# A change to a kernel

A Trainium2 kernel in raw Bass. Each change is traced through the code before it is run; then its result is given, and at the end why.

## The inputs

From the reference program:

~~~python
D_MODEL = 1024
BATCH = 1
SEQ = 2048
DEPTH = 1
DEC_BATCH = 8
DEC_SEQ = 8
PAST_LEN = 8192
PAGE_SIZE = 128
N_HEADS = 8
N_KV_HEADS = 2
HEAD_DIM = 64
GQA_GROUP = N_HEADS // N_KV_HEADS
N_IDX_HEADS = 8
D_IDX = 64
TOPK_MAX = 256
HGRN_HEADS = 4
HGRN_DK = 128
HGRN_DV = 128
HGRN_CHUNK = 64
NUM_BUCKETS = 32
MAX_EXACT = 16
MAX_DISTANCE = 128
ATTN_WIDTH = N_HEADS * HEAD_DIM
HGRN_WIDTH = HGRN_HEADS * HGRN_DV
MIX_WIDTH = ATTN_WIDTH + HGRN_WIDTH
D_FF = 4 * D_MODEL
QUERY_BLOCK = 128
EPS = 1e-6
kernel_name = "hymba_dsa_hgrn2_sandwich_step"
_drawn_inputs = setup_inputs
def setup_inputs(seed: int = 0) -> dict:
    key = jax.random.key(seed)
    ks = jax.random.split(key, 24)
    n_pages = PAST_LEN // PAGE_SIZE
    used = DEC_BATCH * n_pages
    n_phys = used + max(1, used // 4)
    proj = sum(_split_sizes())
    def nrm(k, shape, scale=1.0):
        return jax.random.normal(k, shape, dtype=jnp.float32) * scale
    def gain(k, shape):
        return 1.0 + nrm(k, shape, 0.02)
    page_table = jax.random.permutation(ks[0], n_phys)[:used].reshape(DEC_BATCH, n_pages).astype(jnp.int32)
    return {
        "x_prompt": nrm(ks[1], (BATCH, SEQ, D_MODEL)),
        "x_sample": nrm(ks[2], (DEC_BATCH, DEC_SEQ, D_MODEL)),
        "cache_k": nrm(ks[3], (DEPTH, n_phys, PAGE_SIZE, N_KV_HEADS, HEAD_DIM)),
        "cache_v": nrm(ks[4], (DEPTH, n_phys, PAGE_SIZE, N_KV_HEADS, HEAD_DIM)),
        "cache_idx_k": nrm(ks[5], (DEPTH, n_phys, PAGE_SIZE, D_IDX)),
        "state_hgrn": nrm(ks[6], (DEPTH, DEC_BATCH, HGRN_HEADS, HGRN_DK, HGRN_DV), 0.5),
        "page_table": page_table,
        "rel_bias": nrm(ks[7], (NUM_BUCKETS, N_HEADS), 0.5),
        "hgrn_lb_logits": nrm(ks[8], (DEPTH + 1, HGRN_HEADS * HGRN_DK)),
        "norm_pre_mix": gain(ks[9], (DEPTH, D_MODEL)),
        "norm_post_mix": gain(ks[10], (DEPTH, D_MODEL)),
        "norm_pre_mlp": gain(ks[11], (DEPTH, D_MODEL)),
        "norm_post_mlp": gain(ks[12], (DEPTH, D_MODEL)),
        "w_in": nrm(ks[13], (DEPTH, D_MODEL, proj), D_MODEL ** -0.5),
        "w_out": nrm(ks[14], (DEPTH, MIX_WIDTH, D_MODEL), MIX_WIDTH ** -0.5),
        "hgrn_out_norm": gain(ks[15], (DEPTH, HGRN_WIDTH)),
        "w_up": nrm(ks[16], (DEPTH, D_MODEL, D_FF), D_MODEL ** -0.5),
        "w_down": nrm(ks[17], (DEPTH, D_FF, D_MODEL), D_FF ** -0.5),
    }
def setup_inputs(seed=0):
    import zlib
    import numpy as np
    out = dict(_drawn_inputs(seed))
    spreads = {}
    factors = {'norm_post_mix': 10.737,
     'norm_pre_mlp': 37.81,
     'norm_post_mlp': 61.421,
     'hgrn_out_norm': 10.901,
     'rel_bias': 3.639,
     'cache_k': 3.232}
    for name, (base, spread) in spreads.items():
        noise = np.random.default_rng([zlib.crc32(name.encode()), seed]).standard_normal(out[name].shape)
        drawn = base * np.exp(spread * noise) if base else spread * noise
        out[name] = __import__('jax').numpy.asarray(drawn.astype(out[name].dtype))
    for name, factor in factors.items():
        out[name] = (out[name] * factor).astype(out[name].dtype)
    return out
~~~

## The kernel

This version passes the check below. Parts that the changes do not touch are left out, as marked.

~~~python
import math
from contextlib import ExitStack
import numpy as np
import concourse.bass as bass
from concourse import mybir
F32 = mybir.dt.float32
F32R = mybir.dt.float32r
BF16 = mybir.dt.bfloat16
I32 = mybir.dt.int32
ALU = mybir.AluOpType
ACT = mybir.ActivationFunctionType
AX = mybir.AxisListType
D = 1024
T = 2048
NS, TS = 8, 8
TA = T + NS * TS
P = 128
KD = D // P
HEADS, KVH, DH = 8, 2, 64
GROUP = HEADS // KVH
IH, DI = 8, 64
RH, DK = 4, 128
# ... lines 23 to 33 left out
SKEW = 3 * P
LEVELS = 7
LEAST_K = 1e-37
ST = 512
NST = T // ST
class Chain:
    def __init__(self, eng, sem, base=0):
        self.eng, self.sem, self.base, self.n = eng, sem, base, 0
    def __call__(self, ins):
        self.n += 1
        ins.then_inc(self.sem, 1)
        self.eng.wait_ge(self.sem, self.base + self.n)
def memory(nc, ctx):
    def sb(name, shape, dt=F32):
        return ctx.enter_context(nc.sbuf_tensor(name, shape, dt))
    def ps(name, shape, dt=F32):
        return ctx.enter_context(nc.psum_tensor(name, shape, dt))
    def sem(name):
        return nc.alloc_semaphore(name)
# ... lines 53 to 56 left out
def projections(nc, io, sc):
    RAW = 3
    CW = 2 * ST
    KV = 328
    SR = NS * TS
# ... lines 62 to 67 left out
    with ExitStack() as ctx:
        sb, ps, sem = memory(nc, ctx)
        raw = sb("w_in_raw", [P, RAW, CW])
        w2 = sb("w_in_parts", [P, 2, 2, CW], F32R)
        xt, xs = sb("x_sb", [P, 4, D]), sb("x_sample_sb", [SR, D])
        aT, aT_s = sb("hT", [P, 2, 2, KD, ST], F32R), sb("hT_sample", [P, KD, 2, SR], F32R)
# ... lines 74 to 80 stand in the diff
        qst = sb("q_stage", [P, 4, ST])
        kvst = sb("kv_stage", [P, 4, 392])
        vst = sb("v_stage", [P, 4, ST])
        ex = sb("exp_neg", [P, 4, ST])
        fw = sb("forget", [P, 2, ST])
        rst = sb("r_stage", [P, 4, ST])
        kst, bst = sb("k_stage", [P, 2, ST]), sb("b_stage", [P, 2, ST])
        gst, exg = sb("g_stage", [P, 4, ST]), sb("exp_neg_g", [P, 4, ST])
        ghb = sb("gain_hgrn", [P, ST])
# ... lines 90 to 96 left out
        ident_in, gain_in, const_rdy, fold_in = sem("a_ident"), sem("a_gain"), sem("a_const"), sem("a_fold")
# ... lines 98 to 101 left out
        sq_done, rs_done, rs_in = sem("a_sq"), sem("a_rs"), sem("a_rsin")
# ... lines 103 to 106 left out
        expg_done, g_rdy, exr_done, r_rdy = sem("a_expg"), sem("a_grdy"), sem("a_exr"), sem("a_rrdy")
        f_rdy, ln_done, k_rdy, b_rdy = sem("a_f"), sem("a_ln"), sem("a_krdy"), sem("a_brdy")
# ... lines 109 to 115 stand in the diff
        q_s_rdy, exr_s, rq_s_rdy, r_s_rdy, qi_s_rdy, v_s_rdy = (sem(f"a_s_{n}") for n in ("q", "exr", "rq", "r", "qi", "v"))
        LOADS_OF = {"kv": 2, "q": 4}
# ... lines 118 to 134 left out
        def flat(a):
            return a.rearrange("p c t -> p (c t)")
        with nc.Block() as block:
# ... lines 138 to 260 left out
            def _(act):
# ... lines 262 to 285 left out
                def leave(i, kind, n):
# ... lines 287 to 296 left out
                    elif kind in ("q", "qi"):
                        act.wait_ge(q_out[n], 32 * i + (16 if kind == "qi" else 0))
                        act.activation(qst[:, n, :], z, ACT.Copy, scale=0.125).then_inc(freed_by[kind], 1)
                    elif kind == "rq":
                        act.wait_ge(f_rdy, 4 * i + n + 1)
                        act.activation(ex[:, n, :], z, ACT.Exp, scale=-1.0).then_inc(exr_done, 1)
# ... lines 303 to 313 left out
                def sample(p):
# ... lines 315 to 321 left out
                    if p == 9:
                        act.wait_ge(sT_ps, KINDS.index("rg") + 1)
                        act.activation(exg_s, acc[0:SR, bank_s("rg"), :], ACT.Exp, scale=-1.0).then_inc(expg_s, 1)
                    if p == 12:
                        sample_rows("rf")
                    if p == 14:
                        act.activation(flat(ex_f[:, :, :]), turned_rows("rf"), ACT.Exp, scale=-1.0).then_inc(exf_s, 1)
                    if p == 16:
                        sample_rows("q")
                    if p == 17:
                        act.wait_ge(f_s_rdy, 2)
                        act.activation(lf_s[:, :, :], f_s[:, :, :], ACT.Ln).then_inc(ln_s, 1)
                    if p == 18:
                        act.activation(flat(qst_s[:, :, :]), turned_rows("q"), ACT.Copy, scale=0.125).then_inc(q_s_rdy, 1)
                    if p == 20:
                        sample_rows("rq")
                    if p == 22:
                        z = turned_rows("rq")
                        act.activation(flat(ex_r[:, :, :]), z, ACT.Exp, scale=-1.0).then_inc(exr_s, 1)
                        act.activation(flat(rst_s[:, :, :]), z, ACT.Copy).then_inc(rq_s_rdy, 1)
                    if p == 24:
                        sample_rows("qi")
                    if p == 26:
                        act.activation(flat(qist_s[:, :, :]), turned_rows("qi"), ACT.Copy, scale=0.125).then_inc(qi_s_rdy, 1)
# ... lines 346 to 351 stand in the diff
                hi(1)
                act.wait_ge(gain_in, 16)
                for k in range(KD):
                    turned_high(0, k, k)
                for i in range(NST):
                    for p in range(PER):
# ... lines 358 to 363 left out
                            for n in range(3):
                                leave(i, kind, n)
# ... lines 366 to 371 stand in the diff
                        if p % 4 == 3 and kind != "kv":
                            leave(i, kind, 3)
                        if (i, p) == (0, 0):
                            act.wait_ge(lb_exp, 1)
                            act.activation(lbt[:, 0:2, :], lbt[:, 0:2, :], ACT.Exp).then_inc(lb_exp, 1)
# ... lines 377 to 380 left out
                        if i == END - 1 and p == 10:
                            act.wait_ge(xs_in, 16)
                            act.activation(junk[0:SR, :], xs[:, :], ACT.Square, accum_out=stat_s[:, 0:1]).then_inc(sq_s, 1)
                            act.wait_ge(sq_s, 1)
                        if i == END - 1 and p == 14:
                            act.wait_ge(rs_s_in, 1)
                            act.activation(stat_s[:, 2:3], stat_s[:, 1:2], ACT.Ln).then_inc(rs_s, 1)
                            act.wait_ge(rs_s, 1)
                            act.activation(stat_s[:, 3:4], stat_s[:, 2:3], ACT.Exp, scale=-0.5).then_inc(rs_s, 1)
                        if i == END - 1 and p == 19:
                            act.wait_ge(turned_s, KD)
                            for k in range(KD):
                                act.activation(aT_s[:, k, 0, :], acc[:, 7, k * SR:(k + 1) * SR], ACT.Copy, scale=gain[:, k:k + 1]).then_inc(hs_hi, 1)
# ... lines 394 to 396 left out
            def _(dve):
# ... lines 398 to 412 left out
                def rows(i):
                    dve.wait_ge(rs_done, 2 * i + 2)
# ... lines 415 to 428 left out
                def leave(i, kind, n):
                    wait_unit(dve, i, kind, n)
                    z = acc[:, bank(i, kind, n), :]
                    if kind == "kv":
# ... lines 433 to 435 left out
                        dve.sem_inc(kv_rdy, 1)
                    else:
                        dve.wait_ge(expg_done, 4 * i + n + 1)
                        dve.wait_ge(g_out[n], 16 * i)
                        dve.tensor_tensor(gst[:, n, :], z, ghb[:, :], ALU.mult).then_inc(g_mul, 1)
# ... lines 441 to 449 left out
                def forget(i, c):
                    e = ex[:, c, :]
                    dve.wait_ge(exf_done, 4 * i + c + 1)
# ... lines 453 to 461 stand in the diff
                    dve.tensor_tensor_scan(bst[:, c % 2, :], smask[:, :], fw[:, 1, :], 0.0, ALU.mult, ALU.add).then_inc(b_rdy, 1)
                def query(i, c):
# ... lines 464 to 468 left out
                def sample_keys_turned():
                    dve.wait_ge(kT_s_ps, 1)
                    dve.tensor_copy(flat(kTs_s[:, :, :]), acc[:, 6, 0:2 * SR]).then_inc(kT_s_rdy, 1)
                def sample(p):
                    if p == 4:
                        dve.wait_ge(sT_ps, 1)
                        keys_values(kvst_s, acc[0:SR, bank_s("kv"), :])
                        dve.sem_inc(kv_s_rdy, 1)
                    if p == 10:
                        dve.wait_ge(expg_s, 1)
                        dve.tensor_tensor(gst_s, acc[0:SR, bank_s("rg"), :], ghb[0:SR, :], ALU.mult).then_inc(g_mul_s, 1)
                    if p == 15:
                        dve.wait_ge(exf_s, 1)
                        one_over(ex_f[:, :, :])
                        scale, shift = (lbt[:, n, :].rearrange("p (c o) -> p c o", o=1).to_broadcast([P, RH, SR]) for n in (3, 2))
                        dve.tensor_tensor(f_s[:, :, :], ex_f[:, :, :], scale, ALU.mult).then_inc(f_s_rdy, 1)
# ... lines 485 to 488 left out
                    if p == 17:
                        dve.wait_ge(ln_s, 1)
                        dve.tensor_tensor_scan(flat(bst_s[:, :, :]), flat(smask_s[:, :, :]), flat(lf_s[:, :, :]), 0.0,
# ... lines 492 to 497 left out
                    if p == 25:
# ... lines 499 to 504 stand in the diff
                lo(1)
                dve.wait_ge(gain_in, 16)
# ... lines 507 to 512 stand in the diff
                dve.sem_inc(lb_exp, 1)
                for i in range(NST):
                    for p in range(PER):
# ... lines 516 to 526 left out
                        if (i, p) == (0, 0):
                            dve.wait_ge(lb_exp, 2)
# ... lines 529 to 564 left out
            def _(pe):
# ... lines 566 to 612 left out
                for i in range(NST):
                    h = aT[:, i % 2, :, :, :]
                    for p in range(PER):
# ... lines 616 to 620 left out
                        for n in range(4):
# ... lines 622 to 626 left out
                            for k2 in range(2):
                                k = 2 * kk + k2
                                first, last = k == 0, k == KD - 1
# ... lines 630 to 678 left out
def recurrence_prompt(nc, io, sc, gidx, gkv, ahead):
    NCH = T // P
    ORDER = [6, 5, 0, 1, 2, 3, 4]
    SLOTS = LEVELS - 1
    SUBS = 2 * (LEVELS - 1)
    with ExitStack() as ctx:
        sb, ps, sem = memory(nc, ctx)
# ... lines 686 to 693 stand in the diff
        X = sb("level_factors", [P, LEVELS, RH * P])
        eb = sb("exp_b", [P, 2, RH, P])
        qe = sb("q_exp_b", [P, 2, RH, P])
        kd = sb("k_decayed", [P, RH, P])
        kdn = sb("k_decayed_rows", [P, RH, P])
        AT = sb("pair_weights", [P, 2, RH, P])
# ... lines 700 to 702 left out
        st = sb("head_stats", [P, 4, RH])
        lv = ps("levels", [P, 4, RH * P])
        pT, pO, pS = ps("kd_T", [P, RH * P]), ps("o", [P, 2, RH * P]), ps("s_new", [P, RH * P])
        const_rdy = sem("r_const")
        in_rdy = [sem(f"r_in{b}") for b in range(2)]
# ... lines 708 to 722 stand in the diff
            with eng.Fori(1, NCH // 2 - 1) as j:
                for par in range(2):
                    body(2 * j + par, j, par)
            for par in range(2):
                body(NCH - 2 + par, NCH // 2 - 1, par)
        def is_last(g):
            return isinstance(g, int) and g == NCH - 1
        def slot_of(n):
            return max(n - 1, 0)
        def halves(a, l):
            m = 1 << l
            v = a.rearrange("p (n w) -> p n w", w=2 * m)
            return v[:, :, 0:m], v[:, :, m:2 * m], v[:, :, m - 1:m]
        def flat(a):
            return a.rearrange("p h t -> p (h t)")
        with nc.Block() as block:
# ... lines 739 to 745 stand in the diff
                                     sc[src][:, :, bass.ds(g * P, P)].rearrange("h p t -> p h t")).then_inc(in_rdy[par], 16)
                    sp.dma_start(vt[:, par, :, :].rearrange("p h v -> p (h v)"),
                                 sc["ri"][bass.ds(g * P, P), :]).then_inc(in_rdy[par], 16)
# ... lines 749 to 751 left out
                def store(g, par):
                    sp.wait_ge(done, g + 1)
                    sp.sem_inc(spare, 1)
                    sp.dma_start(sc["mix"][bass.ds(g * P, P), 512:1024],
# ... lines 756 to 772 left out
                with sp.Fori(0, NCH // 2 - 1) as j:
                    for par in range(2):
                        sp.wait_ge(s_done, 2 * j + par + 1)
                        sp.sem_inc(spare, 1)
# ... lines 777 to 781 left out
                for b in range(2):
                    sp.wait_ge(mix_out[b], 16 * (NCH // 2 + b))
                sp.wait_ge(s_rdy, NCH)
                sp.dma_start(io["state_prompt"].rearrange("o b h d v -> d (o b h) v"), S[:, :, :]).then_inc(st_out, 16)
                sp.wait_ge(st_out, 16)
            @block.gpsimd
            def _(pool):
# ... lines 789 to 794 left out
                def body(g, j, par):
                    pool.wait_ge(in_rdy[par], 64 * j + 64)
                    pool.wait_ge(bk_rdy, g + 1)
                    pool.sem_inc(spare, 1)
                    for n in range(1, LEVELS):
                        l = ORDER[n]
                        m = 1 << l
                        pool.wait_ge(exp_done, LEVELS * g + (n - 1 if n >= 3 else 0))
                        of, os, _ = halves(dif[:, n % 2, :], l)
# ... lines 804 to 806 left out
                        pool.tensor_tensor(of, ref, kf, ALU.subtract).then_inc(sub_done, 1)
# ... lines 808 to 811 left out
            def _(act):
# ... lines 813 to 815 left out
                def squares(g, par):
                    act.wait_ge(o_done, g + 1)
                    for h in range(RH):
                        act.activation(junk[:, :], pO[:, par, h * P:(h + 1) * P], ACT.Square,
                                       accum_out=st[:, 0, h:h + 1]).then_inc(sq_done, 1)
                        act.wait_ge(sq_done, RH * g + h + 1)
# ... lines 822 to 835 stand in the diff
                    act.activation(eb[:, par, :, :], bt[:, par, :, :], ACT.Exp).then_inc(eb_done, 1)
                    act.wait_ge(bk_rdy, g + 1)
                    if not first:
                        act.wait_ge(lv_done, SLOTS * (g - 1) + 1)
                    H = P // 2
                    for h in range(RH):
                        act.activation(X[:, ORDER[0], h * P:h * P + H], bk[:, par, h, 0:H], ACT.Exp, bias=bt[:, par, h, H - 1:H], scale=-1.0)
                        i = act.activation(X[:, ORDER[0], h * P + H:(h + 1) * P], bt[:, par, h, H:P], ACT.Exp, bias=mid[:, par, h:h + 1])
                    i.then_inc(exp_done, 1)
                    for n in range(1, LEVELS):
                        act.wait_ge(sub_done, SUBS * g + 2 * n)
# ... lines 847 to 871 stand in the diff
                pages, odd, base = (ahead[n] for n in ("pages", "odd_half", "base"))
                dve.wait_ge(x_pages, 32)
# ... lines 874 to 876 left out
                for c in range(8):
                    dve.tensor_scalar(gidx[:, :, c], base[:, 0, :], float(c), None, ALU.add).then_inc(x_idx, 1)
# ... lines 879 to 885 stand in the diff
                    dve.wait_ge(s_done, g + 1)
                    for h in range(RH):
                        i = dve.scalar_tensor_tensor(S[:, h, :], S[:, h, :], eb[:, par, h, P - 1:P], pS[:, h * P:(h + 1) * P],
                                                     ALU.mult, ALU.add)
                    i.then_inc(s_rdy, 1)
# ... lines 891 to 920 stand in the diff
                    q = qt[:, par, :, :]
                    def pick(slot):
# ... lines 923 to 930 stand in the diff
                        dve.wait_ge(o_done, g - 1)
                    dve.tensor_tensor(qe[:, par, :, :], q, eb[:, par, :, :], ALU.mult).then_inc(qe_rdy, 1)
                    for n in range(LEVELS):
                        dve.wait_ge(exp_done, LEVELS * g + n + 1)
                        _, x, _ = halves(X[:, ORDER[n], :], ORDER[n])
                        _, qs, _ = halves(flat(q), ORDER[n])
# ... lines 937 to 939 left out
                        if n == 3 and not first:
                            add_state(g - 1, 1 - par)
# ... lines 942 to 964 stand in the diff
                        if not (isinstance(g, int) and g == 0 and slot < 4):
                            pe.wait_ge(cp_done, SLOTS * g + slot - 3)
                        return lv[:, (slot + 2 * par) % 4, :]
                    o = bank_free(0)
                    for h in range(RH):
                        pe.matmul(o[:, h * P:(h + 1) * P], kt[:, par, h, :], qt[:, par, h, :], start=True, stop=True, skip_group_check=True)
                    for n in range(2):
                        m = 1 << ORDER[n]
                        pe.wait_ge(x_rdy, LEVELS * g + n + 1)
                        for h in range(RH):
                            for s in range(h * P, (h + 1) * P, 2 * m):
                                r = s - h * P
                                mm = pe.matmul(o[r:r + m, s + m:s + 2 * m], X[:, ORDER[n], s:s + m], X[:, ORDER[n], s + m:s + 2 * m],
                                               start=True, stop=True, skip_group_check=True)
                    mm.then_inc(lv_done, 1)
                    for slot in range(1, SLOTS):
                        o = bank_free(slot)
                        pe.wait_ge(x_rdy, LEVELS * g + slot + 2)
# ... lines 983 to 986 left out
                    pe.wait_ge(kd_rdy, g + 1)
                    pe.wait_ge(kdn_rdy, g)
                    for h in range(RH):
                        mm = pe.transpose(pT[:, h * P:(h + 1) * P], kd[:, h, :], ident[:, :])
                    mm.then_inc(kdT_done, 1)
                    pe.wait_ge(qe_rdy, g + 1)
# ... lines 993 to 995 left out
                    pe.wait_ge(cp_done, SLOTS * g + SLOTS)
# ... lines 997 to 1001 left out
                    pe.wait_ge(kdn_rdy, g + 1)
# ... lines 1003 to 1025 left out
def attention(nc, io, sc):
    with ExitStack() as ctx:
        sb, _, _ = memory(nc, ctx)
# ... lines 1029 to 1049 left out
        with ExitStack() as pctx:
            score = memory(nc, pctx)[0]("score", [P, SOFF[NT]])
            with ExitStack() as sctx:
                sb = memory(nc, sctx)[0]
                score_s = sb("scoreS", [P, NEWC])
                first = {n: sb(n, shape, dt) for n, shape, dt in (
# ... lines 1056 to 1070 left out
def score_prompt_and_search_sample(nc, io, sc, score, score_s, keep, first):
# ... lines 1072 to 1074 left out
    with ExitStack() as ctx:
        sb, ps, sem = memory(nc, ctx)
# ... lines 1077 to 1080 left out
        later = first["later"]
        dots = ps("dots", [P, DB, 2 * ST])
        pc, bt = ps("folded_counts", [P, ST])[:, 0:1], ps("bias_turned", [P, ST])[:, 0:SKEW]
# ... lines 1084 to 1095 left out
        fold, fold2, biti, bitn = (first[n] for n in ("fold", "fold_twice", "bits", "bits_negated"))
# ... lines 1097 to 1227 left out
def mark_prompt_and_recur_sample(nc, io, sc, score, keep, entry):
    LV = 3
# ... lines 1230 to 1233 left out
    with ExitStack() as ctx:
        sb, ps, sem = memory(nc, ctx)
# ... lines 1236 to 1247 left out
        later = sb("laterC", [P, P], I32)
        const_rdy, chain, side_rdy, F_rdy, bad_rdy = (sem("b_" + n) for n in ("const", "chain", "side", "F", "bad"))
# ... lines 1250 to 1252 left out
        ident, lmask, ind = sb("identS", [P, P]), sb("level_masksS", [P, LEVELS + 1, P], I32), sb("seq_of", [NQ, NS])
        S0 = sb("states", [P, NS * RH, P])
        eb, qe, kd = (sb(n, [P, RH, NQ]) for n in ("s_exp_b", "s_q_exp_b", "s_kd"))
        X = sb("s_factors", [P, LV, RH * NQ])
        AT, kdn, Vm = sb("s_pairs", [NQ, RH, NQ]), sb("s_kd_rows", [NQ, RH, P]), sb("v_by_seq", [NQ, NS, RH * P])
        oT, junk, mxs, st = sb("s_oT", [P, RH * NQ]), sb("s_junk", [NQ, P]), sb("s_mix", [NQ, RH * P]), sb("s_st", [NQ, 4, RH])
        lv, pK, pO, pR = ps("s_lv", [P, LV + 1, ST]), ps("s_pK", [NQ, ST]), ps("s_pO", [P, ST]), ps("s_pR", [NQ, ST])
# ... lines 1260 to 1264 left out
        filled, v_rdy, kdn_rdy, oT_rdy = sem("s_filled"), sem("s_v_by_seq"), sem("s_kdn"), sem("s_oTr")
        LOADED = 16 * 8
        TILES = SEARCHED[1:] + SEARCHED[:1]
        with nc.Block() as block:
# ... lines 1269 to 1361 left out
            def _(dve):
# ... lines 1363 to 1369 left out
                def recurrence():
# ... lines 1371 to 1395 left out
                    for slot in range(LV + 1):
                        dve.copy_predicated(AT[:, :, :], lmask[0:NQ, slot:slot + 1, 0:NQ].to_broadcast([NQ, RH, NQ]),
                                            lv[0:NQ, slot, 0:RH * NQ].rearrange("p (h t) -> p h t", h=RH)).then_inc(pick, 1)
                        dve.wait_ge(pick, slot + 1)
                    yield 8
                    dve.wait_ge(a_st, 9)
                    link(dve.tensor_scalar(st[:, 1, :], st[:, 0, :], 1.0 / DK, EPS, ALU.mult, ALU.add))
# ... lines 1403 to 1407 left out
                    yield 10
                    dve.wait_ge(a_st, 11)
# ... lines 1410 to 1417 stand in the diff
                    dve.sem_inc(d_st, 99 - link.n)
                    for n in range(4, 2 * RH):
# ... lines 1420 to 1426 left out
                link = Chain(dve, chain)
# ... lines 1428 to 1437 left out
                dve.sem_inc(F_rdy, 1)
                sample_until(-1)
                dve.wait_ge(const_rdy, 16)
# ... lines 1441 to 1443 left out
                dve.sem_inc(early_rdy, 1)
# ... lines 1445 to 1491 left out
def attend_prompt(nc, io, sc, E, entry):
    PAIRS = [(i, n) for i in range(NT) for n in range(KVH)]
    UNITS = [(i, GROUP * n + g) for i, n in PAIRS for g in range(GROUP)]
    with ExitStack() as ctx:
        sb, ps, sem = memory(nc, ctx)
# ... lines 1497 to 1500 left out
        bias = sb("bias_parts", [P, 2, HEADS, 2 * P], F32R)
        near, V, k_first, ident, fold = (entry[n] for n in ("near", "v", "k", "ident", "fold"))
        ET = sb("probs_T", [P, 3, 2, ST], F32R)
        OT = sb("attn_T", [P, 2, ST])
        least = sb("least_so_far", [P, 2, 4])
# ... lines 1506 to 1512 left out
        k_rdy = sem("p_k")
# ... lines 1514 to 1529 left out
        def beside(p, n):
            if p == 0:
                return range(0)
            have, of = first_step[p] - first_step[p - 1], first_chunk[p + 1] - first_chunk[p]
# ... lines 1534 to 1839 left out
NQ = NS * TS
# ... lines 1841 to 1850 left out
        sb, ps, sem = memory(nc, ctx)
# ... lines 1852 to 2014 left out
def mark_sample(nc, io, score, bad, keep):
    NX, Y = NR // 2, 4
    NG = NX // Y
    with ExitStack() as ctx:
        sb, ps, sem = memory(nc, ctx)
# ... lines 2020 to 2022 left out
        before, own = sb("y_before", [P, NG, P]), sb("y_own", [P, 2, Y * P])
# ... lines 2024 to 2026 left out
        fold, back, backb = sb("y_fold", [P, P]), sb("y_back", [P, P]), sb("y_back_bf", [P, P], BF16)
# ... lines 2028 to 2031 left out
        ld, d_cnt, folded, chain, F_rdy, side_rdy = (sem("y_" + n) for n in ("ld", "dc", "fo", "ch", "F", "side"))
# ... lines 2033 to 2111 left out
def attend_sample_and_search_prompt(nc, io, sc, bad, gkv, score, keep):
# ... lines 2113 to 2117 left out
    with ExitStack() as ctx:
        sb, ps, sem = memory(nc, ctx)
# ... lines 2120 to 2124 left out
        K, V = sb("k_rows", [P, KB, RC * P]), sb("v_rowsS", [P, VB, RC * P])
# ... lines 2126 to 2137 left out
        o_done, o_rdy, out, chain = sem("z_o"), sem("z_or"), sem("z_out"), sem("z_chain")
# ... lines 2139 to 2160 left out
        def first(phase):
# ... lines 2162 to 2170 left out
        with nc.Block() as block:
# ... lines 2172 to 2321 left out
            def _(act):
                def counts():
                    for r in range(ROUNDS):
                        for m, i in enumerate(AT_):
# ... lines 2326 to 2331 left out
                            act.activation(ja[:, n % 2, 0:WIDTH[i]], score[:, SOFF[i]:SOFF[i + 1]], ACT.Sign,
                                           bias=cf[:, c:c + 1], accum_out=cnt[:, c:c + 1]).then_inc(a_cnt, 1)
# ... lines 2334 to 2456 left out
SR = NS * TS
HALVES, QUADS = 2, KD // 2
ORDER_OF_PRODUCTS = ("P1", "P2", "P6", "P5", "P7", "P3", "P4")
NPROD = len(ORDER_OF_PRODUCTS)
# ... lines 2461 to 2471 left out
def output_and_mlp(nc, io, sc):
    TILES = NT + 1
    LOAD = 3
    SAMPLE = 0
    RAW, SLOTS, AHEAD, UP_BANKS = 12, NPROD, 5, 8
# ... lines 2477 to 2487 left out
    ORDER = (P6, P7, P4, P1, P5, P2, P3)
# ... lines 2489 to 2492 left out
    SAMPLE_FROM, SAMPLE_TO, NPIECE = 2, 3 * 2 * ROWS_OF, 64
# ... lines 2494 to 2498 left out
    with ExitStack() as ctx:
        _, _, sem = memory(nc, ctx)
# ... lines 2501 to 2503 left out
        with ExitStack() as world:
# ... lines 2505 to 2514 left out
            gain, ident, st = sb("gain_pre_mlp", [P, KD]), sb("identO", [P, P]), sb("stats_out", [P, 4, 2 * TILES])
# ... lines 2516 to 2527 left out
        with ExitStack() as world:
# ... lines 2529 to 2543 left out
            fold = sb("foldD", [P, SR])
# ... lines 2545 to 2547 left out
        mix_in, x_in = ([sem(f"o_{n}{b}") for b in range(LOAD)] for n in ("mix", "x"))
# ... lines 2549 to 2570 left out
        flat = lambda a: a.rearrange("b s d -> (b s) d")
# ... lines 2572 to 2604 left out
        def sample_pieces(s):
            x, of = s - SAMPLE_FROM, SAMPLE_TO - SAMPLE_FROM
# ... lines 2607 to 2626 left out
        def tokens_of(row):
            if row == "sample":
                return slice(T, TA)
            r, second = row
            t = (8 * (r // 4) + 4 * second + r % 4) * P
            return slice(t, t + P)
        def rows_of(row):
            if row == "sample":
                return SR, zb[0:SR, :]
            r, second = row
# ... lines 2637 to 3396 left out
_SCRATCH = {"qT": (4, P, TA), "qiT": (4, P, TA), "rqT": (RH, P, TA), "rkT": (RH, P, TA), "rbT": (RH, P, TA),
            "ri": (TA, 512), "rg": (TA, 512), "wi": (TA, IH), "kT": (P, TA), "kiT": (P, TA), "mix": (TA, D), "skew": (HEADS, P, SKEW),
            "x1": (TA, D), "hT_s": (P, KD * NS * TS), "xc": (2, 7, P, 4, 512), "hs": (7, 8, P, 16, 128),
            "ws": (16, 4, P, 512), "wt": (4, 16, P, 512)}
def constants():
    t, s = np.arange(P)[:, None], np.arange(P)[None, :]
    n = np.maximum(255 - np.arange(SKEW), 0)
    nf = np.maximum(n, 1).astype(np.float32)
    large = MAX_EXACT + (np.log(nf / np.float32(MAX_EXACT)) / np.float32(math.log(MAX_DIST / MAX_EXACT))
                         * np.float32(BUCKETS - MAX_EXACT)).astype(np.int32)
# ... lines 3407 to 3412 stand in the diff
    wide = lambda a: np.ascontiguousarray(np.broadcast_to(a, (P, len(a))))
    scan = np.ones((P, ST), np.float32)
    scan[:, ::P] = 0.0
    scan_s = np.ones((P, NS * TS), np.float32)
    scan_s[:, ::TS] = 0.0
    a, b = np.arange(P)[:, None], np.arange(P)[None, :]
    row = np.arange(P)
    r2, hq, q = row // 64, row % 64, row % TS
    push = np.zeros((P, 2, NS, HQ), np.float32)
# ... lines 3422 to 3425 left out
    new = np.arange(TS)
    sample = {
        "seq_of": (np.arange(NQ)[:, None] // TS == np.arange(NS)[None, :]).astype(np.float32),
        "odd_half": np.stack([(row % 2) * 8, (row % 2) * 4], 1).astype(np.float32),
        "same_query": ((r2[:, None, None] == np.arange(2)[None, :, None])
                       & (q[:, None, None] == new[None, None, :])).astype(np.float32),
        "unseen_new": ((r2[:, None] == 0) | (new[None, :] > q[:, None])).astype(np.int32),
        "fold": (a % 64 == b % 64).astype(np.float32), "fold_twice": 2.0 * (a % 64 == b % 64).astype(np.float32),
        "minus_other_half": -((a == b + 64) & (b < 64)).astype(np.float32),
        "push_rows": push.reshape(P, -1)}
    return {**sample, "ident": np.eye(P, dtype=np.float32), "least_count": wide(np.array(least, np.float32)),
# ... lines 3437 to 3443 stand in the diff
        for n in ("k", "v"):
            io[f"{n}_{g}"] = io[f"{n}_{g}"].rearrange("o b t n d -> (o b t) (n d)")
# ... lines 3446 to 3448 left out
    io = views(io)
# ... lines 3450 to 3452 left out
def kernel(**inputs):
# ... lines 3454 to 3459 left out
    io = {n: nc.dram_tensor("in_" + n, a.shape, mybir.dt.from_np(a.dtype), kind="ExternalInput").ap() for n, a in arrays.items()}
    for n, shape in _OUTS:
        io[n] = nc.dram_tensor("out_" + n, shape, F32, kind="ExternalOutput").ap()
    sc = {n: nc.dram_tensor("scratch_" + n, shape, F32).ap() for n, shape in _SCRATCH.items()}
    sc["bad"] = nc.dram_tensor("scratch_bad", (P, OFF[NT]), BF16).ap()
# ... lines 3465 to 3467 left out
~~~

## The check

Each version is built for the chip and then run in the instruction-level simulator with its race detector on. The run must end, and the outputs must be finite and agree with the reference within bounds. A version can fail by a data race, a semaphore race, a deadlock, NaN or inf, wrong values, a read of memory that it has not written, or a refusal by the build. The simulator fills memory that was never written with NaN and refuses most reads of bytes that still belong to an earlier tile.

## Change 1, to the kernel above

~~~diff
--- before.py
+++ after.py
@@ -74,7 +74,7 @@
         ident = sb("identA", [P, P])
         gain = sb("gain_pre_mix", [P, KD])
         lbl, lbt = sb("lb_logits", [P, 2, RH]), sb("lb_work", [P, 4, RH])
-        fold = sb("foldA", [P, SR])
+        fold, one = sb("foldA", [P, SR]), sb("oneA", [P, 1])
         smask, smask_s = sb("scan_mask", [P, ST]), sb("scan_mask_sample", [P, RH, SR])
         stat, stat_s = sb("row_stats", [P, 4, 4]), sb("row_stats_sample", [SR, 4])
         junk = sb("squares_in", [P, D], BF16)
@@ -109,7 +109,7 @@
         kT_ps, kT_rdy, kT_out = sem("a_kTps"), sem("a_kTrdy"), [sem(f"a_kTout{j}") for j in range(2)]
         q_out, kv_out, v_out, g_out, r_out = ([sem(f"a_{n}out{t}") for t in range(4)] for n in ("q", "kv", "v", "g", "r"))
         k_out, b_out = ([sem(f"a_{n}out{b}") for b in range(2)] for n in "kb")
-        chain, lb_exp = sem("a_chain"), sem("a_lbexp")
+        chain, lb_exp, one_rdy = sem("a_chain"), sem("a_lbexp"), sem("a_one")
         s_done, zrow_rdy, sT_ps, s_out = sem("a_s_done"), sem("a_s_rows"), sem("a_s_T"), sem("a_s_out")
         kv_s_rdy, kT_s_ps, kT_s_rdy, expg_s, g_mul_s, g_s_rdy = (sem(f"a_s_{n}") for n in ("kv", "kTps", "kT", "expg", "gmul", "g"))
         exf_s, f_s_rdy, k_s_rdy, ln_s, b_s_rdy = (sem(f"a_s_{n}") for n in ("exf", "f", "k", "ln", "b"))
@@ -346,6 +346,7 @@
                     if p == 27:
                         act.wait_ge(sT_ps, NK)
                         act.activation(vst_s, acc[0:SR, bank_s("ri"), :], ACT.Copy).then_inc(v_s_rdy, 1)
+                act.wait_ge(one_rdy, 1)
                 squares(0)
                 roots(0)
                 hi(0)
@@ -366,6 +367,8 @@
                         if 12 <= p < 20 and p % 2:
                             c = (p - 13) // 2
                             act.wait_ge(f_rdy, 4 * i + c + 1)
+                            act.wait_ge(k_out[c % 2], 16 * (2 * i + c // 2))
+                            act.activation(kst[:, c % 2, :], fw[:, 0, :], ACT.Relu, bias=one[:, 0:1], scale=-1.0).then_inc(k_rdy, 1)
                             act.wait_ge(b_rdy, 4 * i + c)
                             act.activation(fw[:, 1, :], fw[:, 0, :], ACT.Ln).then_inc(ln_done, 1)
                         hi(PER * i + p + 2)
@@ -453,9 +456,6 @@
                     one_over(e)
                     dve.wait_ge(ln_done, 4 * i + c)
                     dve.tensor_scalar(fw[:, 0, :], e, lbt[:, 3, c:c + 1], lbt[:, 2, c:c + 1], ALU.mult, ALU.add).then_inc(f_rdy, 1)
-                    dve.wait_ge(f_rdy, 4 * i + c + 1)
-                    dve.wait_ge(k_out[c % 2], 16 * (2 * i + c // 2))
-                    dve.tensor_scalar(kst[:, c % 2, :], fw[:, 0, :], -1.0, 1.0, ALU.mult, ALU.add).then_inc(k_rdy, 1)
                 def decay(i, c):
                     dve.wait_ge(ln_done, 4 * i + c + 1)
                     dve.wait_ge(b_out[c % 2], 16 * (2 * i + c // 2))
@@ -499,6 +499,7 @@
                         dve.wait_ge(g_mul_s, 1)
                         one_over(exg_s)
                         dve.tensor_tensor(gst_s, gst_s, exg_s, ALU.mult).then_inc(g_s_rdy, 1)
+                dve.memset(one[:, :], 1.0).then_inc(one_rdy, 1)
                 mean(0)
                 rows(0)
                 lo(0)
@@ -507,6 +508,7 @@
                 for k in range(KD):
                     turned_low(0, k, k)
                 dve.wait_ge(const_rdy, 16 * (3 + RH))
+                link(dve.tensor_scalar(ghb[:, :], ghb[:, :], -0.5, None, ALU.mult))
                 link(dve.tensor_tensor(lbt[:, 2, :], lbl[:, 0, :], lbl[:, 1, :], ALU.max))
                 link(dve.tensor_tensor(lbt[:, 0, :], lbl[:, 0, :], lbt[:, 2, :], ALU.subtract))
                 link(dve.tensor_tensor(lbt[:, 1, :], lbl[:, 1, :], lbt[:, 2, :], ALU.subtract))
@@ -686,8 +688,9 @@
         qt, kt, bt = (sb(n, [P, 2, RH, P]) for n in ("r_q", "r_k", "r_b"))
         vt, gt = sb("r_v", [P, 2, RH, P]), sb("r_g", [P, 2, RH, P])
         ident = sb("identR", [P, P])
-        lmask = sb("level_masks", [P, SLOTS, P], I32)
-        kc, lk = sb("k_clamped", [P, RH, P]), sb("log_k", [P, RH, P])
+        joined = sb("level_mask_joined", [P, 1, P], I32)
+        second = sb("level_masks_second", [P, SLOTS - 1, RH * P // 2], I32)
+        lk, least = sb("log_k", [P, RH, P]), sb("least_k", [P, 1])
         bk = sb("b_less_log_k", [P, 2, RH, P])
         mid = sb("minus_b_mid", [P, 2, RH])
         dif = sb("less_ref", [P, 2, RH * P])
@@ -708,15 +711,14 @@
         gate_rdy = [sem(f"r_gate{b}") for b in range(2)]
         mix_out = [sem(f"r_mix{b}") for b in range(2)]
         sub_done, exp_done, eb_done = sem("r_sub"), sem("r_exp"), sem("r_eb")
-        kc_rdy, lk_rdy, bk_rdy, decay_rdy = sem("r_kc"), sem("r_lk"), sem("r_bk"), sem("r_decay")
+        least_rdy, lk_rdy, bk_rdy, kd_rdy = sem("r_least"), sem("r_lk"), sem("r_bk"), sem("r_kd")
         x_rdy, lv_done, cp_done = sem("r_x"), sem("r_lv"), sem("r_cp")
-        qe_rdy, kd_rdy, kdT_done, kdn_rdy = sem("r_qe"), sem("r_kd"), sem("r_kdT"), sem("r_kdn")
+        qe_rdy, kdT_done, kdn_rdy = sem("r_qe"), sem("r_kdT"), sem("r_kdn")
         o_done, s_done, s_rdy, sq_done = sem("r_o"), sem("r_s"), sem("r_srdy"), sem("r_sq")
         ms_rdy, rs_done, mix_rdy, done = sem("r_ms"), sem("r_rs"), sem("r_mixr"), sem("r_done")
-        chain, spare, st_out = sem("r_chain"), sem("r_spare"), sem("r_stout")
+        vy_rdy, root_rdy, spare, st_out = sem("r_vy"), sem("r_root"), sem("r_spare"), sem("r_stout")
         x_zero, x_pages, x_base, x_idx, x_ld, x_rows = (sem("r_x_" + n) for n in ("zero", "pages", "base", "idx", "ld", "rows"))
         qb, wd, kn = (ahead[n] for n in ("qi_blocks", "wi_rows", "ki_new"))
-        CHAIN = 4
         def chunks(eng, body):
             for par in range(2):
                 body(par, 0, par)
@@ -739,7 +741,8 @@
             @block.sync
             def _(sp):
                 sp.dma_start(ident[:, :], io["ident"]).then_inc(const_rdy, 16)
-                sp.dma_start(lmask[:, :, :], io["levels_joined"]).then_inc(const_rdy, 16)
+                sp.dma_start(joined[:, :, :], io["levels_joined"]).then_inc(const_rdy, 16)
+                sp.dma_start(second[:, :, :], io["levels_second"]).then_inc(const_rdy, 16)
                 def load(g, par):
                     for dst, src in ((bt, "rbT"), (qt, "rqT"), (kt, "rkT")):
                         sp.dma_start(dst[:, par, :, :],
@@ -822,14 +825,19 @@
                 def roots(g):
                     act.wait_ge(ms_rdy, g + 1)
                     act.activation(st[:, 2, :], st[:, 1, :], ACT.Ln).then_inc(rs_done, 1)
-                    act.wait_ge(rs_done, 2 * g + 1)
+                    act.wait_ge(rs_done, 3 * g + 1)
                     act.activation(st[:, 3, :], st[:, 2, :], ACT.Exp, scale=-0.5).then_inc(rs_done, 1)
-                def log_k(g):
-                    act.wait_ge(kc_rdy, g + 1)
+                    act.wait_ge(rs_done, 3 * g + 2)
+                    act.activation(st[:, 2, :], st[:, 3, :], ACT.Square).then_inc(rs_done, 1)
+                def log_k(g, j, par):
+                    act.wait_ge(in_rdy[par], 64 * j + 64)
                     act.wait_ge(bk_rdy, g)
-                    act.activation(lk[:, :, :], kc[:, :, :], ACT.Ln).then_inc(lk_rdy, 1)
+                    act.sem_inc(spare, 1)
+                    act.activation(lk[:, :, :], kt[:, par, :, :], ACT.Ln, bias=least[:, 0:1]).then_inc(lk_rdy, 1)
                 def body(g, j, par):
                     first = isinstance(g, int) and g == 0
+                    def decayed(h):
+                        return act.activation(kd[:, h, :], bk[:, par, h, :], ACT.Exp, bias=bt[:, par, h, P - 1:P], scale=-1.0)
                     act.wait_ge(in_rdy[par], 64 * j + 64)
                     if not (isinstance(g, int) and g < 2):
                         act.wait_ge(s_rdy, g - 1)
@@ -847,25 +855,30 @@
                         if not first:
                             act.wait_ge(lv_done, SLOTS * (g - 1) + slot_of(n) + 1)
                         act.activation(X[:, ORDER[n], :], dif[:, n % 2, :], ACT.Exp).then_inc(exp_done, 1)
+                        if n == 1:
+                            act.wait_ge(kdT_done, g)
+                            decayed(0)
+                            decayed(1)
+                        if n == 2:
+                            decayed(2)
+                            decayed(3).then_inc(kd_rdy, 1)
                         if n == 3 and not first:
                             squares(g - 1, 1 - par)
-                    act.wait_ge(kdT_done, g)
-                    for h in range(RH):
-                        i = act.activation(kd[:, h, :], bt[:, par, h, :], ACT.Exp, bias=bt[:, par, h, P - 1:P], scale=-1.0)
-                    i.then_inc(decay_rdy, 1)
-                    if not is_last(g):
-                        log_k(g + 1)
+                        if n == 4 and not is_last(g):
+                            log_k(g + 1, j + par, 1 - par)
                     if not first:
                         act.wait_ge(s_done, g)
                         roots(g - 1)
                     act.wait_ge(kdT_done, g + 1)
                     act.activation(kdn[:, :, :].rearrange("p h t -> p (h t)"), pT[:, :], ACT.Copy).then_inc(kdn_rdy, 1)
-                log_k(0)
+                act.wait_ge(least_rdy, 1)
+                log_k(0, 0, 0)
                 chunks(act, body)
                 squares(NCH - 1, 1)
                 roots(NCH - 1)
             @block.vector
             def _(dve):
+                dve.memset(least[:, :], LEAST_K).then_inc(least_rdy, 1)
                 dve.memset(AT[:, :, :, :], 0.0).then_inc(spare, 1)
                 dve.memset(S[:, :, :], 0.0).then_inc(spare, 1)
                 dve.wait_ge(spare, 2)
@@ -879,7 +892,7 @@
                 for c in range(4):
                     dve.tensor_scalar(gkv[:, :, c], base[:, 1, :], float(c), None, ALU.add).then_inc(x_idx, 1)
                 dve.wait_ge(x_idx, 12)
-                dve.wait_ge(const_rdy, 32)
+                dve.wait_ge(const_rdy, 48)
                 dve.sem_inc(mix_out[1], 16)
                 def add_state(g, par):
                     dve.wait_ge(o_done, g + 1)
@@ -891,30 +904,30 @@
                 def mean(g):
                     dve.wait_ge(sq_done, RH * g + RH)
                     dve.tensor_scalar(st[:, 1, :], st[:, 0, :], 1.0 / DK, EPS, ALU.mult, ALU.add).then_inc(ms_rdy, 1)
-                def tail(g, j, par):
-                    link = Chain(dve, chain, CHAIN * g)
-                    dve.wait_ge(rs_done, 2 * g + 2)
-                    y, v, a = st[:, 3, :], st[:, 1, :], st[:, 2, :]
-                    link(dve.tensor_tensor(a, y, y, ALU.mult))
-                    link(dve.tensor_tensor(a, a, v, ALU.mult))
-                    link(dve.tensor_scalar(a, a, -0.5, 1.5, ALU.mult, ALU.add))
-                    link(dve.tensor_tensor(y, y, a, ALU.mult))
+                def root_one(g):
+                    dve.wait_ge(rs_done, 3 * g + 3)
+                    dve.sem_inc(spare, 1)
+                    dve.tensor_tensor(st[:, 2, :], st[:, 2, :], st[:, 1, :], ALU.mult).then_inc(vy_rdy, 1)
+                def root_two(g):
+                    dve.wait_ge(vy_rdy, g + 1)
+                    dve.sem_inc(spare, 1)
+                    dve.scalar_tensor_tensor(st[:, 3, :], st[:, 2, :], -3.0, st[:, 3, :], ALU.add, ALU.mult).then_inc(root_rdy, 1)
+                def mix(g, j, par):
+                    dve.wait_ge(root_rdy, g + 1)
                     dve.wait_ge(gate_rdy[par], 16 * j + 16)
                     dve.wait_ge(mix_out[par], 16 * (j + par))
+                    dve.sem_inc(spare, 1)
                     for h in range(RH):
                         dve.scalar_tensor_tensor(mx[:, par, h, :], pO[:, par, h * P:(h + 1) * P], st[:, 3, h:h + 1],
                                                  gt[:, par, h, :], ALU.mult, ALU.mult).then_inc(mix_rdy, 1)
                     dve.wait_ge(mix_rdy, RH * g + RH)
                     dve.sem_inc(done, 1)
-                    assert link.n == CHAIN
-                def clamp_k(g, j, par):
+                def middle(g, j, par):
                     dve.wait_ge(in_rdy[par], 64 * j + 64)
-                    dve.wait_ge(lk_rdy, g)
-                    dve.sem_inc(spare, 1)
                     dve.tensor_scalar(mid[:, par, :], bt[:, par, :, P // 2 - 1], -1.0, None, ALU.mult).then_inc(spare, 1)
-                    dve.tensor_scalar(kc[:, :, :], kt[:, par, :, :], LEAST_K, None, ALU.max).then_inc(kc_rdy, 1)
                 def less_log_k(g, par):
                     dve.wait_ge(lk_rdy, g + 1)
+                    dve.sem_inc(spare, 1)
                     dve.tensor_tensor(bk[:, par, :, :], bt[:, par, :, :], lk[:, :, :], ALU.subtract).then_inc(bk_rdy, 1)
                 def body(g, j, par):
                     first = isinstance(g, int) and g == 0
@@ -923,8 +936,15 @@
                         dve.wait_ge(lv_done, SLOTS * g + slot + 1)
                         dve.wait_ge(cp_done, SLOTS * g + slot)
                         dve.sem_inc(spare, 1)
-                        dve.copy_predicated(AT[:, par, :, :], lmask[:, slot:slot + 1, :].to_broadcast([P, RH, P]),
-                                            lv[:, (slot + 2 * par) % 4, :].rearrange("p (h t) -> p h t", h=RH)).then_inc(cp_done, 1)
+                        level = lv[:, (slot + 2 * par) % 4, :]
+                        if slot == 0:
+                            dve.copy_predicated(AT[:, par, :, :], joined[:, :, :].to_broadcast([P, RH, P]),
+                                                level.rearrange("p (h t) -> p h t", h=RH)).then_inc(cp_done, 1)
+                        else:
+                            l = ORDER[slot + 1]
+                            _, out, _ = halves(flat(AT[:, par, :, :]), l)
+                            _, of, _ = halves(level, l)
+                            dve.copy_predicated(out, second[:, slot - 1, :].rearrange("p (n m) -> p n m", m=1 << l), of).then_inc(cp_done, 1)
                     dve.wait_ge(eb_done, g + 1)
                     dve.wait_ge(in_rdy[par], 64 * j + 64)
                     if not (isinstance(g, int) and g < 2):
@@ -942,23 +962,27 @@
                         if n == 4 and not first:
                             mean(g - 1)
                         if n == 5 and not is_last(g):
-                            clamp_k(g + 1, j + par, 1 - par)
-                    dve.wait_ge(decay_rdy, g + 1)
-                    dve.tensor_tensor(kd[:, :, :], kd[:, :, :], kt[:, par, :, :], ALU.mult).then_inc(kd_rdy, 1)
+                            middle(g + 1, j + par, 1 - par)
+                    if not first:
+                        root_one(g - 1)
                     if not is_last(g):
                         less_log_k(g + 1, 1 - par)
+                    if not first:
+                        root_two(g - 1)
                     pick(SLOTS - 1)
                     if not first:
-                        tail(g - 1, j - 1 + par, 1 - par)
-                clamp_k(0, 0, 0)
+                        mix(g - 1, j - 1 + par, 1 - par)
+                middle(0, 0, 0)
                 less_log_k(0, 0)
                 chunks(dve, body)
                 add_state(NCH - 1, 1)
                 mean(NCH - 1)
-                tail(NCH - 1, NCH // 2 - 1, 1)
+                root_one(NCH - 1)
+                root_two(NCH - 1)
+                mix(NCH - 1, NCH // 2 - 1, 1)
             @block.tensor
             def _(pe):
-                pe.wait_ge(const_rdy, 32)
+                pe.wait_ge(const_rdy, 48)
                 def body(g, j, par):
                     pe.wait_ge(in_rdy[par], 64 * j + 64)
                     def bank_free(slot):
@@ -1410,8 +1434,7 @@
                     y, vv, a = st[:, 3, :], st[:, 1, :], st[:, 2, :]
                     link(dve.tensor_tensor(a, y, y, ALU.mult))
                     link(dve.tensor_tensor(a, a, vv, ALU.mult))
-                    link(dve.tensor_scalar(a, a, -0.5, 1.5, ALU.mult, ALU.add))
-                    link(dve.tensor_tensor(y, y, a, ALU.mult))
+                    link(dve.scalar_tensor_tensor(y, a, -3.0, y, ALU.add, ALU.mult))
                     for h in range(RH):
                         link(dve.scalar_tensor_tensor(mxs[:, h * P:(h + 1) * P], pR[:, h * P:(h + 1) * P], st[:, 3, h:h + 1],
                                                       g[:, h * P:(h + 1) * P], ALU.mult, ALU.mult))
@@ -3407,6 +3430,8 @@
     bucket = np.where(n < MAX_EXACT, n, np.minimum(large, BUCKETS - 1))
     lev = np.stack([t == s] + [((t // (2 * m)) == (s // (2 * m))) & ((t % (2 * m)) < m) & ((s % (2 * m)) >= m)
                     for m in (1 << np.arange(LEVELS))], 1)
+    halves = [lev[:, l + 1, :].reshape(P, P >> (l + 1), 2 << l)[:, :, 1 << l:].reshape(P, P // 2) for l in range(LEVELS - 2)]
+    second = np.stack([np.tile(a, (1, RH)) for a in halves], 1).astype(np.int32)
     dt_, at_ = split_search()
     least = [2 * TOPK - 1 - WIDTH[i] if i in at_ else TOPK for i in search_columns(dt_, at_)[1]]
     bits = np.array([1 << b for b in range(30, -1, -1)] + [0], np.uint32)
@@ -3437,7 +3462,7 @@
             "bit_values": wide(bits.astype(np.float32)), "bits": wide(bits.view(np.int32)),
             "bits_negated": wide((bits ^ np.uint32(1 << 31)).view(np.int32)), "scan_mask": scan, "scan_mask_sample": scan_s,
             "bucket_of": (np.arange(BUCKETS)[:, None] == bucket[None, :]).astype(np.float32),
-            "levels": lev.astype(np.int32), "levels_joined": np.concatenate([lev[:, 0:1] | lev[:, 6:7] | lev[:, 7:8], lev[:, 1:6]], 1).astype(np.int32), "later": (s > t).astype(np.int32)}
+            "levels": lev.astype(np.int32), "levels_joined": (lev[:, 0:1] | lev[:, 6:7] | lev[:, 7:8]).astype(np.int32), "levels_second": second, "later": (s > t).astype(np.int32)}
 def views(io):
     io = dict(io)
     for g in ("prompt", "sample"):
~~~

### Trace

1. The diff, hunk by hunk.
- projections: adds `one` [P,1] and semaphore `one_rdy`. ACT waits for it. `kst = 1 - f` moves from DVE to ACT as a Relu. DVE memsets `one` and scales `ghb` by -0.5.
- recurrence_prompt buffers: `lmask` becomes `joined` [P,1,P] and `second` [P,5,256]. `kc` goes and `least` [P,1] arrives.
- semaphores: `kc_rdy`, `decay_rdy`, `chain` go. `least_rdy`, `vy_rdy`, `root_rdy` arrive. `const_rdy` now reaches 48.
- ACT: `roots` makes three increments. `log_k` reads `kt` directly, with a wait on `in_rdy` and a new `act.sem_inc(spare, 1)`. `kd` comes from `bk`, and `log_k(g + 1)` moves to n == 4.
- DVE: memset of `least`. `tail` becomes `root_one`, `root_two`, `mix`. `clamp_k` becomes `middle`. `pick` covers only second halves for slots 1 to 5.
- PE: waits for 48.
- sample recurrence: two links become one. constants: `levels_joined` and `levels_second`.

2. Do the new k rows race? ACT waits `f_rdy` 4i+c+1 and `k_out[c % 2]` 16*(2i+c//2). For i=0 the thresholds are 0,0,16,16; for i=3, c=3 it is 112, which is seven earlier stores of buffer 1. `fw[:, 0, :]` is next overwritten after DVE's wait `ln_done` 4i+c for the next c, and that Ln sits behind the Relu on ACT, whose queue is strict FIFO by the Trainium skill (PSUM page). Relu(1-f) equals 1-f for f ≤ 1. `one` is filled before its `one_rdy` increment, and ACT waits for that before its first block. Closed, apart from SP's store order, which is left out.

3. Does the scale of -0.5 cancel? The old root was y(1.5 - 0.5a). The new one is (a - 3)y = -2y(1.5 - 0.5a). Times -0.5 in `ghb`, the product is unchanged. `ghb` feeds both `gst` and `gst_s`, and both recurrences change. The link on `ghb` waits before the loop starts. Which loads feed `const_rdy` there is left out. In the sample, `dve.sem_inc(d_st, 99 - link.n)` absorbs one link fewer. Closed for values.

4. Do the masks agree? Slot 1 uses ORDER[2] = 0 and `second` index 0, built from `lev[:, 1]`. Slot 3 uses l=2, index 2, `lev[:, 3]`. Slot 5 uses l=4, index 4, `lev[:, 5]`. Each head contributes 64 columns, tiled four times to 256. `halves` over 512 columns gives n·m = 256 in the same order; at l=0 the shape is [P,256,1], at l=4 [P,16,16]. The mask is zero in first halves, so nothing selected is lost. The joined mask keeps the diagonal and levels 5 and 6. `copy_predicated` takes one PSUM input and SBUF operands starting at partition 0. Three constant loads give 48. Buffers change from 3072+2048 bytes to 512+5120+4, a growth of 516 bytes before padding. Closed.

5. Is `kd` right, and free when written? exp(b_end - bk) = exp(b_end - b)·k, and for k = 0 it is at most about 1e-37. ACT waits `kdT_done` g at n == 1, already reached at the end of its body g-1. `decayed(3)` increments `kd_rdy` after the other three on one FIFO queue. `bk[1-par]` is overwritten in body g after DVE waited `exp_done` 7g+7, and those exps follow the reads of body g-1. Closed.

6. Can `log_k(g + 1)` at n == 4 block? It needs `bk_rdy` g+1, reached in DVE body g-1, and the load of chunk g+1. The `s_done` that SP waits for before refilling that buffer belongs to chunk g-1. For g=2 the index becomes j+par = 1, par 1, so `in_rdy[1]` ≥ 128: the second load of that buffer, four DMAs each. The last chunk skips it. `lk` was read before `bk_rdy` g+1. No cycle appears.

7. Root handshake: `rs_done` waits are 1,2,3 for g=0, 22,23,24 for g=7 and 46,47,48 for g=15. Square overwrites `st[:, 2, :]` only after Exp finished. `root_one` waits for all three, `root_two` for `vy_rdy`, `mix` for `root_rdy`. The next Ln waits `ms_rdy`, which follows the previous `mix` on DVE. In body g, `root_one(g - 1)` needs ACT's `roots(g - 1)`, which needs `mean(g - 1)` from DVE n == 4. That is earlier in DVE order. Closed.

8. Is `spare` still only a dummy? One wait reads it. Behind the memset of `least`, DVE has
`dve.memset(AT[:, :, :, :], 0.0).then_inc(spare, 1)`
`dve.memset(S[:, :, :], 0.0).then_inc(spare, 1)`
`dve.wait_ge(spare, 2)`.
That wait means both memsets only if every other increment is ordered after it or after both memsets. GpSimd's `pool.sem_inc(spare, 1)` stands behind `bk_rdy` g+1, which DVE raises after the wait. SP's printed increments stand behind `done` g+1 and `s_done` ≥ 1, which need `bk_rdy` and later work. These are all ordered after it.

9. The new ACT increment: `log_k(0, 0, 0)` runs
`act.wait_ge(least_rdy, 1)`
`act.wait_ge(in_rdy[par], 64 * j + 64)`, which is 64
`act.wait_ge(bk_rdy, g)`, which is 0 and holds at once
`act.sem_inc(spare, 1)`.
`least_rdy` is raised by the memset of `least`, which stands before both large memsets. `in_rdy[0]` comes from four DMA loads of chunk 0, whose printed lines have no DVE dependency. Nothing printed orders ACT's increment after DVE's wait.

10. Was it ordered before? The old `log_k(0)` waited `kc_rdy` ≥ 1, raised in `clamp_k(0, 0, 0)` after `dve.wait_ge(spare, 2)`, and had no `spare` increment. Both protections changed together.

11. By hand: the AT memset finishes and `spare` is 1. The loads land early and ACT makes it 2. The wait passes while the S memset may still run. So two different sets of increments can meet threshold 2. With slow loads the memsets supply both, and the data are then good, but the order is still not established. SP's prologue is partly left out; a hidden wait there on the DVE start could order chunk 0's load, but no printed line shows one.

12. Do the other new waits share this fault? `least_rdy` and `one_rdy` each have one increment, while `vy_rdy`, `root_rdy` and `kd_rdy` have one producer each. None does. `mid` is written before `bk` on DVE and read by ACT after `bk_rdy` g+1. Closed.

13. Weighing: masks, algebra, the `kd` handover and the root handshake all close. The one fault is ACT's prologue increment of `spare`, concurrent with DVE's wait for 2. It is met at the very start of the prompt recurrence, and an order-based race detector should report it whatever the timing. The forecast is a semaphore race, with the unseen SP prologue as the remaining doubt.

Verdict before the run: it fails with a semaphore race (chance of passing: 12 in 100).

### Result

The version failed with a semaphore race.

~~~text
SemaphoreRace: Activation (I-6401) increments semaphore 130:r_spare from 2 to 3 and is not ordered after DVE (I-6856)'s wait for it >= 2, which can be met by DVE (I-6853) (incremented it to 1), DVE (I-6854) (incremented it to 2) and also by DVE (I-6853) (incremented it to 1) and this update: on hardware the wait may pass after either.
~~~

## Trying a fix

Step 9 found it: Activation I-6401 is the `spare` increment in `log_k(0, 0, 0)`; DVE I-6853 and I-6854 are the memsets of `AT` and `S`, I-6856 the wait for 2. Filling `least` after that wait makes `least_rdy` supply the missing order.

~~~diff
--- before.py
+++ after.py
@@ -879,8 +879,8 @@
             @block.vector
             def _(dve):
-                dve.memset(least[:, :], LEAST_K).then_inc(least_rdy, 1)
                 dve.memset(AT[:, :, :, :], 0.0).then_inc(spare, 1)
                 dve.memset(S[:, :, :], 0.0).then_inc(spare, 1)
                 dve.wait_ge(spare, 2)
+                dve.memset(least[:, :], LEAST_K).then_inc(least_rdy, 1)
                 pages, odd, base = (ahead[n] for n in ("pages", "odd_half", "base"))
                 dve.wait_ge(x_pages, 32)
~~~

ACT reaches its `spare` increment only after `least_rdy` is 1, and the memset that raises it now stands behind DVE's wait for 2. The increment is therefore ordered after the wait. No count or buffer changes, and DVE's wait needs nothing from ACT, so no cycle arises. The remaining risk is a second fault hidden by the first, in left-out waits of the SP prologue or on `d_st`; it weighs little. Chance of passing: 83 in 100.

The patched version passed the check.

The pass confirms that the reported race is gone and no second fault shows in the simulator; the patched version was not run on a chip. The patch cures the fault and keeps the change. It gives up ACT's chance to start `log_k(0, 0, 0)` beside the two large memsets. A semaphore of their own for those memsets would be another place to mend.

## Why change 1 failed

By the check's rule, an increment that a wait does not count, but that can also meet it in place of a counted one, must be ordered after the wait or after the increments it counted. Before the change, `kc_rdy` stood behind the wait.

On a chip the wait could pass with the `S` memset unfinished. Data harm is unlikely: twelve DVE instructions and `dve.wait_ge(x_idx, 12)` precede any printed use; the Trainium skill (VectorE page) says one intervening DVE op removed its stale read.

The trace in hindsight. The forecast before the first run was right. Steps 9 and 11 decided it, and both hold: step 11 gives the same alternative as the message. Step 10 names what protected the earlier kernel.

Recounted: growth 5636 - 5120 = 516 bytes, `rs_done` 22, 23, 24 for g=7 and 46, 47, 48 for g=15, `k_out` 112, `const_rdy` 48.

The failing run settles the doubt in steps 11 and 13: no hidden wait in SP's prologue orders the increment. Steps 2 and 3 rested partly on left-out lines; the pass of the patched version supports their closings in the simulator.

To carry over. When an increment of a shared semaphore is added on another engine, list every wait on that semaphore and check that each execution of the increment that a wait does not count, the first one and prologue calls included, is ordered after that wait or after the increments that the wait counts. When a replaced handshake such as `kc_rdy` disappears, check what else it ordered.
